# A change to a kernel

A Trainium2 kernel in Tile. Each change is traced through the code before it is run; then its result is given, and at the end why.

## The inputs

From the reference program:

~~~python
D_MODEL = 1024
BATCH = 1
SEQ = 1024
DEPTH = 1
DEC_BATCH = 1
DEC_SEQ = 32
PAST_LEN = 512
CHUNK = 64
N_META = 16
N_HEADS = 8
QK_NOPE = 128
QK_ROPE = 64
V_DIM = 128
QK_DIM = QK_NOPE + QK_ROPE
Q_LORA = 384
KV_LORA = 256
D_SSM = D_MODEL
SSM_GROUP = 16
N_GROUPS = D_SSM // SSM_GROUP
SSM_STATE = 64
D_FF = 4 * D_MODEL
Q_BLOCK = 128
ROPE_THETA = 10000.0
EPS = 1e-6
ATTN_SCALE = QK_DIM ** -0.5
NEG_INF = -1e30
O_KV = Q_LORA
O_KR = O_KV + KV_LORA
O_SSM = O_KR + QK_ROPE
O_GA = O_SSM + D_SSM
O_GB = O_GA + D_MODEL
IN_COLS = O_GB + D_MODEL
kernel_name = "mla_s5_gated_streaming_encoder_step"
~~~

The reference program's inputs, by name, type and shape:

~~~text
x_prompt: float32 [1, 1024, 1024]
x_sample: float32 [1, 32, 1024]
cache_latent: float32 [1, 1, 512, 256]
cache_krope: float32 [1, 1, 512, 64]
cache_meta_latent: float32 [1, 1, 16, 256]
cache_meta_krope: float32 [1, 1, 16, 64]
state_ssm_re: float32 [1, 1, 64, 64]
state_ssm_im: float32 [1, 1, 64, 64]
meta_tokens: float32 [16, 1024]
norm_mix: float32 [1, 1024]
w_in: float32 [1, 1024, 3776]
q_lora_norm: float32 [1, 384]
w_uq: float32 [1, 384, 8, 192]
q_nope_norm: float32 [1, 128]
q_rope_norm: float32 [1, 64]
kv_lora_norm: float32 [1, 256]
k_rope_norm: float32 [1, 64]
w_ukv: float32 [1, 256, 8, 256]
k_nope_norm: float32 [1, 128]
w_o_attn: float32 [1, 8, 128, 1024]
ssm_a_re: float32 [1, 64, 64]
ssm_a_im: float32 [1, 64, 64]
ssm_log_dt: float32 [1, 64]
ssm_b_re: float32 [1, 64, 64, 16]
ssm_b_im: float32 [1, 64, 64, 16]
ssm_c_re: float32 [1, 64, 16, 64]
ssm_c_im: float32 [1, 64, 16, 64]
ssm_d: float32 [1, 1024]
w_glu_v: float32 [1, 1024, 1024]
w_glu_g: float32 [1, 1024, 1024]
w_out: float32 [1, 1024, 1024]
norm_mlp: float32 [1, 1024]
w_mlp_up: float32 [1, 1024, 4096]
w_mlp_down: float32 [1, 4096, 1024]
~~~

## The kernel

This version passes the check below. Parts that the changes do not touch are left out, as marked.

~~~python
from contextlib import ExitStack
import math
import numpy as np
import concourse.bass as bass
import concourse.tile as tile
from concourse import mybir
from concourse._compat import with_exitstack
F32 = mybir.dt.float32
F32R = mybir.dt.float32r
BF16 = mybir.dt.bfloat16
I32 = mybir.dt.int32
AF = mybir.ActivationFunctionType
ALU = mybir.AluOpType
AX = mybir.AxisListType
PSUM = bass.MemoryType.PSUM
DRAM = bass.MemoryType.DRAM
D = 1024
SEQ = 1024
NM = 16
DS = 32
PAST = 512
H = 8
QL = 384
KL = 256
NQ = 704
T = 8
KC = 134
NT = T * KC
KQ = 132
NQT = T * KQ
CH = [(0, 358), (358, 358), (716, 356)]
CQ = [(0, 352), (352, 352), (704, 352)]
KEYS = 1616
K_EX = 1040
K_CA = 1104
NORM = ("vector","vector","vector")
G3 = [(0, 3), (3, 3), (6, 2)]
GQ = [(t0 * KQ, nt * KQ) for t0, nt in G3]
EPS = 1e-6
SCALE = 192 ** -0.5
NEG = -1e30
GELU_C = math.sqrt(2.0 / math.pi)
TWO_PI_HI = 6.28125
TWO_PI_LO = 2.0 * math.pi - 6.28125
ROUND = 12582912.0
# ... lines 46 to 61 left out
    ident = np.eye(128, dtype=np.float32)
# ... lines 63 to 68 left out
def tile_layer(ctx: ExitStack, tc: tile.TileContext, a: dict, o: list, dbg=None):
    nc = tc.nc
    dbg = dbg or {}
    cst = ctx.enter_context(tc.tile_pool(name="cst", bufs=1))
    wp = ctx.enter_context(tc.tile_pool(name="wp", bufs=2))
    dr = ctx.enter_context(tc.tile_pool(name="dr", bufs=1, space=DRAM))
    ident = cst.tile([128, 128], F32, name="ident")
    nc.sync.dma_start(ident, a["c_ident"])
    def dscr(name, n, shape=(128, NQT)):
        return [dr.tile(list(shape), F32, name=f"{name}{i}") for i in range(n)]
# ... lines 79 to 83 left out
    def put(name, idx, src):
        if name in dbg:
            nc.sync.dma_start(dbg[name][idx], src)
    def split(hi, lo, src, hi_eng, lo_eng):
        if hi_eng is nc.scalar:
            nc.scalar.activation(hi, src, AF.Copy)
        else:
            hi_eng.tensor_copy(hi, src)
        lo_eng.tensor_tensor(lo, src, hi.bitcast(F32), ALU.subtract)
# ... lines 93 to 96 left out
    class Weights:
        def __init__(self, units):
            self.units, self.raw, self.hl, self.n = units, {}, {}, 0
        def load(self, i):
            if i >= len(self.units) or i in self.raw or i in self.hl:
                return
            src, kt, m = self.units[i]
            raw = wp.tile([128, 1152], F32, tag="raw", name="raw", bufs=2)
            nc.sync.dma_start(
                raw[:, :kt * m].rearrange("p (k m) -> p k m", k=kt), src.rearrange("(k p) m -> p k m", p=128)
            )
            self.raw[i] = raw
        def split(self, i):
            if i >= len(self.units) or i in self.hl:
                return
            self.load(i)
            src, kt, m = self.units[i]
            n = kt * m
            raw = self.raw.pop(i)
            wh = wp.tile([128, 1152], F32R, tag="wh", name="wh")
            wl = wp.tile([128, 1152], F32R, tag="wl", name="wl")
            split(wh[:, :n], wl[:, :n], raw[:, :n], nc.scalar, nc.gpsimd)
            v = lambda t: t[:, :n].rearrange("p (k m) -> p k m", k=kt)
            self.hl[i] = (v(wh), v(wl))
        def get(self, split_ahead=True):
            i = self.n
            self.n += 1
            self.split(i)
            if split_ahead:
                self.load(i + 1)
                self.split(i + 1)
            self.load(i + 1)
            self.load(i + 2)
            return self.hl.pop(i)
    def col(w, m, M=128):
        return w[:, m * 128:m * 128 + M]
# ... lines 133 to 138 left out
        w0, M = (m * 128, 128 if m < 5 else 64) if kind == "z" else (NQ + 1024 * "uab".index(kind) + m * 128, 128)
# ... lines 140 to 144 left out
    NG, GK = 8, 4
# ... lines 146 to 149 left out
    for q in range(NG):
        if q + 1 < NG:
            units += ups(q + 1, [0])
        units += [(col(flat("w_mlp_down")[q * 512:(q + 1) * 512], m), GK, 128) for m in range(8)]
        if q + 1 < NG:
            units += ups(q + 1, range(1, GK))
    ws = Weights(units)
    def lin(pool, tag, wh, wl, xh, xl, kt, M=128, chunks=CQ):
        ps = [pool.tile([128, 512], F32, tag=tag, name=tag) for _ in chunks]
        for k in range(kt):
            for p, (w, x) in enumerate(((wh, xh), (wh, xl), (wl, xh))):
                for (c0, n), pt in zip(chunks, ps):
                    nc.tensor.matmul(
                        pt[:M, :n], lhsT=w[:, k, :], rhs=x(k, c0, n),
                        start=(k == 0 and p == 0), stop=(k == kt - 1 and p == 2),
                    )
        return [(c0, n, pt[:M, :n]) for (c0, n), pt in zip(chunks, ps)]
    def rsqrt(pool, v, shape, tag, cap=None):
        R, n = shape
        y, hv, t = (pool.tile([128, cap or n], F32, tag=tag + x, name=tag + x)[:R, :n] for x in "yht")
        e = nc.vector
        e.tensor_scalar(y.bitcast(I32), v.bitcast(I32), -0.5, float(0x5f3759df), op0=ALU.mult, op1=ALU.add)
        e.tensor_scalar(hv, v, -0.5, None, op0=ALU.mult)
        for _ in range(3):
            e.tensor_tensor(t, y, y, ALU.mult)
            e.tensor_tensor(t, t, hv, ALU.mult)
            e.scalar_tensor_tensor(y, t, 1.5, y, op0=ALU.add, op1=ALU.mult)
        return y
    def bcast(ap, n):
        return bass.AP(tensor=ap.tensor, offset=ap.offset, ap=[[0, n]] + [list(x) for x in ap.ap[1:]])
    x_p = a["x_prompt"].rearrange("o (k t) d -> t (o k) d", t=T)
    x_s = a["x_sample"].rearrange("o l d -> (o l) d")
    xes, ges = ExitStack(), ExitStack()
    xnp = xes.enter_context(tc.tile_pool(name="xn", bufs=1, side="right"))
    gps = ges.enter_context(tc.tile_pool(name="gps", bufs=5, space=PSUM))
    with tc.tile_pool(name="s5", bufs=1) as sp, tc.tile_pool(name="sps", bufs=3, space=PSUM) as sps:
        xh = xnp.tile([128, 8, NT], F32R, name="xh")
        xl = xnp.tile([128, 8, NT], F32R, name="xl")
        xfull = [lambda k, c0, n, x=x: x[:, k, c0:c0 + n] for x in (xh, xl)]
        xout = [lambda k, c0, n, x=x: x[:, k].rearrange("p (t c) -> p t c", t=T)[:, c0 // KQ:(c0 + n) // KQ, 0:KQ]
                for x in (xh, xl)]
        def finish(kind, m, M, outs, st):
            for c0, n, ps in outs:
                if kind in "ab":
                    nc.scalar.activation(st[:M, c0:c0 + n], ps, AF.Tanh, scale=0.5)
                else:
                    nc.scalar.activation(st[:M, c0:c0 + n], ps, AF.Copy)
        dst_d = {"u": u_d, "a": ta_d, "b": tb_d, "z": z_d}
        stage = [lambda: sp.tile([128, NT], F32, tag="gst", name="gst", bufs=2)]
        def run_unit(kind, m):
            wh, wl = ws.get()
            M = 64 if (kind, m) == ("z", 5) else 128
            st = stage[0]()
            if kind == "u" or (kind == "z" and m > 2):
                finish(kind, m, M, lin(gps, "acc", wh, wl, *xfull, 8, M, CH), st)
                nc.sync.dma_start(dst_d[kind][m][:M], st[:M])
            else:
                finish(kind, m, M, lin(gps, "acc", wh, wl, *xout, 8, M, GQ), st)
                nc.sync.dma_start(dst_d[kind][m][:, :NQT], st[:, :NQT])
        warm = sp.tile([128, 1], F32, name="warm")
        nc.vector.memset(warm, 0.0)
        nc.scalar.activation(warm, warm, AF.Square)
        gbc = sp.tile([128, D], F32, tag="Gs", name="gbc")
        nc.scalar.dma_start(gbc, bcast(a["norm_mix"], 128))
        X = {}
        spare = iter([("M", 2)] * 2 + [("U", 2)] * 2 + [("Y", 3)] * 3 + [("A", 1), ("Bt", 1)])
        def load_x(t):
            tag, bufs = next(spare)
            X[t] = sp.tile([128, D], F32, tag=tag, name="X", bufs=bufs)[:128 if t < 8 else 48]
            if t < 8:
                nc.sync.dma_start(X[t], x_p[t])
            else:
                nc.sync.dma_start(X[t][0:32], x_s)
                nc.sync.dma_start(X[t][32:48], a["meta_tokens"])
        groups = [(8, 0), (1, 2), (3, 4), (5, 6, 7)]
        for ts in groups:
            for t in ts:
                load_x(t)
            if ts[0] in (1, 3):
                ws.load(ts[0] // 2)
            n = len(ts)
            ss = sp.tile([128, 3], F32, tag="ss", name="ss", bufs=2)[:, :n]
            if ts[0] == 8:
                nc.vector.memset(ss, 1.0)
            for e, t in enumerate(ts):
                sq = sp.tile([128, D], F32, tag="clm", name="sq", bufs=2)
# ... lines 236 to 239 left out
            for e, t in enumerate(ts):
                R = X[t].shape[0]
# ... lines 242 to 246 left out
                if t < 8:
                    for q in range(2):
                        pt = sps.tile([128, 4, 128], F32, tag="sp", name="sp")
# ... lines 250 to 253 left out
                else:
                    pt = sps.tile([128, 8, 6, 8], F32, tag="sp", name="sp")
# ... lines 256 to 269 left out
        with ExitStack() as _:
            del w_units[:2]
            run_unit(*w_units.pop(0))
            def cmul(eng, outr, outi, ar, ai, br, bi, t1, t2, neg=False):
                eng.tensor_tensor(t1, ar, br, ALU.mult)
                eng.tensor_tensor(t2, ai, bi, ALU.mult)
                eng.tensor_tensor(outr, t1, t2, ALU.subtract)
                eng.tensor_tensor(t1, ar, bi, ALU.mult)
                eng.tensor_tensor(t2, ai, br, ALU.mult)
                if neg:
                    nc.vector.scalar_tensor_tensor(outi, t1, -1.0, t2, op0=ALU.mult, op1=ALU.subtract)
                else:
                    eng.tensor_tensor(outi, t1, t2, ALU.add)
            V = nc.vector
            ld = sp.tile([32, 5, 128], F32, name="ld")
# ... lines 285 to 288 left out
            ldt = sp.tile([32, 2, 1], F32, name="ldt")
            nc.sync.dma_start(ldt[:, :, 0], a["ssm_log_dt"].rearrange("o (gp g2) -> (o gp) g2", g2=2))
            V.tensor_copy(ld[:, 4].rearrange("p (a b) -> p a b", a=2), ldt.to_broadcast([32, 2, 64]))
            pp = sps.tile([128, 512], F32, tag="sp", name="sp")
            for q in range(5):
                nc.tensor.transpose(pp[:, 32 * q:32 * q + 32], ld[:, q], ident[:32, :32])
            prm = sp.tile([128, 5, 32], F32, name="prm")
            V.tensor_copy(prm, pp[:, :160].rearrange("p (a b) -> p a b", a=5))
            ar, ai, str_, sti = prm[:, 0], prm[:, 1], prm[:, 2], prm[:, 3]
            tmp = sp.tile([128, 12, 32], F32, name="tmp")
# ... lines 299 to 314 left out
            pw = sp.tile([128, 2, 9, 32], F32, name="pw")
            pc = sp.tile([128, 2, 4, 32], F32, name="pc")
# ... lines 317 to 320 left out
            P = lambda q: (pw[:, 0, q], pw[:, 1, q])
# ... lines 322 to 341 left out
            mg8 = sp.tile([128, 32, 1], F32, name="mg8")
# ... lines 343 to 345 left out
            ek = sp.tile([128, 2, 8, 32], F32, name="ek")
# ... lines 347 to 355 left out
            bb = sp.tile([128, 2, 32, 16], F32, tag="W", name="bb")
            for q, nme in enumerate(("ssm_b_re", "ssm_b_im")):
                nc.sync.dma_start(bb[:, q], a[nme].rearrange("o (gp g2) n c -> (o g2 n) gp c", g2=2))
            bt = sp.tile([128, 2, 32, 16], F32, tag="wxt", name="bt")
            fb = lambda x: x[:, :, None].to_broadcast([128, 32, 16])
            bbar = sp.tile([128, 2, 32, 16], F32, name="bbar")
            cmul(V, bbar[:, 0], bbar[:, 1], fb(fr), fb(fi), bb[:, 0], bb[:, 1], bt[:, 0], bt[:, 1])
            bd = sp.tile([128, 2, 4, 2, 16], F32, name="bd")
            V.memset(bd, 0.0)
            ctr = sp.tile([128, 2, 32, 16], F32, name="ctr")
            for q, nme in enumerate(("ssm_c_re", "ssm_c_im")):
                cl = sp.tile([128, 4, 2, 64], F32, tag="clt", name="cl")
# ... lines 368 to 371 left out
                pp = sps.tile([128, 512], F32, tag="sp", name="sp")
# ... lines 373 to 377 left out
            m16 = sp.tile([128, 16], F32, name="m16")
            nc.sync.dma_start(m16, a["c_m16"])
            dd = sp.tile([128, 8], F32, name="dd")
            ddr = sp.tile([8, 128], F32, name="ddr")
            nc.sync.dma_start(ddr, a["ssm_d"].rearrange("o (j p) -> (o j) p", p=128))
            pp = sps.tile([128, 512], F32, tag="sp", name="sp")
            nc.tensor.transpose(pp[:, 0:8], ddr, ident[:8, :8])
            V.tensor_copy(dd, pp[:, 0:8])
            ext = sp.tile([128, 15, 16], F32, name="ext")
            V.memset(ext[:, 0:7], 0.0)
            xs = sp.tile([128, 2, 4, 136], F32, name="xs")
            V.memset(xs[:, :, :, 0:1], 0.0)
            fin = sp.tile([128, 2, 32, 2], F32, name="fin")
            hold = {}
            def st0(j):
                gs = slice(4 * j, 4 * j + 4)
                U = sp.tile([128, 8, KC], F32, tag="U", name="U", bufs=2)
                for g in range(8):
                    nc.sync.dma_start(U[:, g], u_d[j][16 * g:16 * g + 16].rearrange("c (s k) -> s c k", s=T))
                tb = sp.tile([128, 2, 4, 136], F32, tag="tb", name="tb")
                tt = sp.tile([128, 2, 4, 64], F32, tag="tt", name="tt")
                G = nc.gpsimd
# ... lines 400 to 408 left out
                cl = sp.tile([128, 2, 4, 9, 16], F32, tag="clm", name="clm", bufs=2)
                ct = sp.tile([128, 2, 4, 9, 16], F32, tag="clt", name="clt")
                wx = sp.tile([128, 2, 4, 8, 16], F32, tag="wxt", name="wxt")
# ... lines 412 to 421 left out
            def st1(j):
                cl, wx = hold[j]["cl"], hold[j]["wx"]
                W = sp.tile([128, 2, 4, 128], F32, tag="W", name="W")
                for q in range(2):
                    pp = sps.tile([128, 4, 128], F32, tag="sp", name="sp")
# ... lines 427 to 433 left out
                pk = sps.tile([128, 512], F32, tag="sp", name="sp")
# ... lines 435 to 445 left out
                M = sp.tile([128, 8, 128], F32, tag="M", name="M", bufs=2)
# ... lines 447 to 450 left out
            def st2(j):
                gs = slice(4 * j, 4 * j + 4)
                U, tb, W = hold[j]["U"], hold[j]["tb"], hold[j]["W"]
                G = nc.gpsimd
                for g in range(4):
                    px = sps.tile([128, 512], F32, tag="sp", name="sp")
# ... lines 457 to 470 left out
                A = sp.tile([128, 2, 4, 136], F32, tag="A", name="A")
                Bt = sp.tile([128, 2, 4, 136], F32, tag="Bt", name="Bt")
                cosb = fl(tb)[:, 0:1].to_broadcast([128, 2, 544])
                sinb = fl(tb)[:, 1:2].to_broadcast([128, 2, 544])
                L = sp.tile([128, 4, 136], F32, tag="L", name="L")
# ... lines 476 to 482 left out
                Gs = sp.tile([128, 2, 4, 136], F32, tag="Gs", name="Gs")
# ... lines 484 to 488 left out
                hb = sp.tile([128, 2, 4, KQ], F32, tag="hb", name="hb")
# ... lines 490 to 496 left out
            def st3(j):
                hj = hold.pop(j)
                U, M, cl, hb = hj["U"], hj["M"], hj["cl"], hj["hb"]
                Y = sp.tile([128, 8, KQ], F32, tag="Y", name="Y", bufs=3)
                for gs in ((0, 2, 4), (1, 3, 5), (6,), (7,)):
                    py = sps.tile([128, 512], F32, tag="sp", name="sp")
# ... lines 503 to 516 left out
                yt = sp.tile([128, NQT], F32, tag="Y", name="yt", bufs=3)
                nc.sync.dma_start(yt, y_d[j])
                hold[j] = dict(yt=yt)
            def st4(j):
                yt = hold[j]["yt"]
                w = sp.tile([128, NQT], F32, tag="Y", name="gw", bufs=3)
                nc.scalar.activation(w, yt, AF.Square)
                V.tensor_scalar(w, w, GELU_C * 0.044715, GELU_C, op0=ALU.mult, op1=ALU.add)
                nc.gpsimd.tensor_tensor(w, w, yt, ALU.mult)
                hold[j]["w"] = w
            def st5(j):
                yt, w = hold[j]["yt"], hold[j]["w"]
                nc.scalar.activation(w, w, AF.Tanh)
                V.scalar_tensor_tensor(w, w, 1.0, yt, op0=ALU.add, op1=ALU.mult)
                nc.sync.dma_start(s_d[j], w)
                put("y", j, yt)
                put("s", j, w)
# ... lines 534 to 543 left out
            pp = sps.tile([128, 512], F32, tag="sp", name="sp")
# ... lines 545 to 547 left out
            fo = sp.tile([32, 4, 128], F32, name="fo")
# ... lines 549 to 554 left out
    with tc.tile_pool(name="gl", bufs=1) as gl, tc.tile_pool(name="prp", bufs=3, space=PSUM) as prp:
        sh = gl.tile([128, 8, NQT], F32R, name="sh")
        sl = gl.tile([128, 8, NQT], F32R, name="sl")
        def gst():
            return gl.tile([128, NT], F32, tag="st", name="st", bufs=3)
# ... lines 560 to 570 left out
        kr_es = ctx.enter_context(tc.tile_pool(name="kr", bufs=1, side="right"))
        es = ExitStack()
        atc = es.enter_context(tc.tile_pool(name="atc", bufs=1, side="right"))
        cqh = atc.tile([128, 3, NQT], F32R, name="cqh")
        cql = atc.tile([128, 3, NQT], F32R, name="cql")
        ckh = atc.tile([128, 2, 1600], F32R, name="ckh")
        ckl = atc.tile([128, 2, 1600], F32R, name="ckl")
        qc = atc.tile([128, 9, 64], F32, name="qc")
        qs_ = atc.tile([128, 9, 64], F32, name="qs_")
        gn = atc.tile([128, 128], F32, name="gn")
        krs = kr_es.tile([128, KEYS], F32R, name="krs")
        krl = kr_es.tile([64, KEYS], F32R, name="krl")
        mq = kr_es.tile([1, 128], BF16, name="mq")
        mk = kr_es.tile([1, 64], BF16, name="mk")
        mrow = kr_es.tile([1, 96], BF16, name="mrow")
        ones = gl.tile([128, 128], F32R, name="ones")
        gcol = gl.tile([128, 5], F32, name="gcol")
        cex = gl.tile([128, 2, 48], F32, name="cex")
        lat_o = o[2].rearrange("a b (k t) c -> t (a b k) c", t=T)
        def pp():
            return prp.tile([128, 512], F32, tag="pp", name="pp")
        def prep_init():
            onesf = gl.tile([128, 128], F32, tag="t0", name="onesf")
            nc.vector.memset(onesf, 1.0)
            nc.vector.tensor_copy(ones, onesf)
            grow = gl.tile([5, 128], F32, tag="t1", name="grow")
            nc.sync.dma_start(grow[0:3], a["q_lora_norm"].rearrange("o (m p) -> (o m) p", p=128))
            nc.sync.dma_start(grow[3:5], a["kv_lora_norm"].rearrange("o (m p) -> (o m) p", p=128))
            pt = pp()
            nc.tensor.transpose(pt[:, 0:5], grow, ident[:5, :5])
            nc.vector.tensor_copy(gcol, pt[:, 0:5])
        def prep_const():
# ... lines 603 to 609 left out
            gk = gl.tile([128, 128], F32, tag="t0", name="gk")
            nc.sync.dma_start(gk, bcast(a["k_nope_norm"], 128))
            nc.vector.tensor_tensor(gn, gn, gk, ALU.mult)
            rp = gl.tile([128, 2, 9, 64], F32, tag="pz", name="rp", bufs=1)
            nc.sync.dma_start(rp, a["c_rope"])
            gr = gl.tile([128, 64], F32, tag="t1", name="gr")
# ... lines 616 to 620 left out
        def prep_lat(seg, g):
# ... lines 622 to 624 left out
            z = gl.tile([128, 3, 402], F32, tag="pz", name="pz", bufs=1)[:, :nm, :n]
            sq = gl.tile([128, 402], F32, tag="psq", name="psq")[:, :n]
            ac = gl.tile([128, 402], F32, tag="pac", name="pac")[:, :n]
# ... lines 628 to 632 left out
            hi = gl.tile([128, 402], F32R, tag="phi", name="phi")[:, :n]
            lo = gl.tile([128, 402], F32R, tag="plo", name="plo")[:, :n]
# ... lines 635 to 649 left out
            for t in range(nt):
# ... lines 651 to 653 left out
                ot = gl.tile([128, KL], F32, tag="plat", name="plat", bufs=2)
# ... lines 655 to 660 left out
            if g == 2:
# ... lines 662 to 664 left out
                ot = gl.tile([128, KL], F32, tag="plat", name="plat", bufs=2)
# ... lines 666 to 669 left out
        kn = gl.tile([128, 9, 64], F32, name="kn")
        def prep_kr1():
# ... lines 672 to 678 left out
            ze = gl.tile([64, 48], F32, tag="t0", name="ze")
# ... lines 680 to 686 left out
            sq = gl.tile([128, 9, 64], F32, tag="ksq", name="ksq")
            nc.scalar.activation(sq, kn, AF.Square, scale=0.125)
            ms = gl.tile([128, 9], F32, tag="kms", name="kms")
# ... lines 690 to 692 left out
            rope = gl.tile([128, 2, 9, 64], F32, tag="pz", name="rope", bufs=1)
            nc.sync.dma_start(rope, a["c_ropet"])
            gkr = gl.tile([128, 64], F32, tag="t1", name="gkr")
# ... lines 696 to 706 left out
        def kr_put(pt, R, dsts):
            for d in dsts:
                h_, l_ = d(krs), d(krl)
                nc.scalar.activation(h_, pt[:, :R], AF.Copy)
                nc.vector.tensor_tensor(l_, pt[0:64, :R], d(krs)[0:64].bitcast(F32), ALU.subtract)
        def dup_tr(src, R):
            dup = gl.tile([128, 2, 64], F32, tag="dup", name="dup", bufs=2)[:R]
            nc.gpsimd.tensor_copy(dup, src[:, None, :].to_broadcast([R, 2, 64]))
            pt = pp()
            nc.tensor.transpose(pt[:, :R], dup.rearrange("p a b -> p (a b)"), ident[:R, :R])
            return pt
        def prep_kr2(ts):
            for t in ts:
                if t < 8:
                    pt = dup_tr(kn[:, t], 128)
                    kr_put(pt, 128, [lambda x: x[:, 16:1040].rearrange("p (c t) -> p t c", t=T)[:, t, :]])
                else:
                    pt = dup_tr(kn[:48, 8], 48)
                    kr_put(pt, 48, [lambda x: x[:, K_EX:K_EX + 48]])
                    kr_put(pt, 16, [lambda x: x[:, 0:16]])
        def prep_cache(i):
            R = 128 if i < 4 else 16
            zc = gl.tile([128, KL], F32, tag="plat", name="zc", bufs=2)[:R]
            zr = gl.tile([128, 64], F32, tag="t1", name="zr")[:R]
# ... lines 731 to 750 left out
        def prep():
            if preps:
                for f, *x in preps.pop(0):
                    f(*x)
        for m in range(8):
# ... lines 756 to 763 left out
            for c0, n, ps in lin(gps, "acc", wh, wl, shk, slk, 8):
                c = slice(c0, c0 + n)
                nc.vector.scalar_tensor_tensor(tg[:, c], tg[:, c], 1.0, ps, op0=ALU.add, op1=ALU.mult)
            nc.vector.scalar_tensor_tensor(tg, tbt, 1.0, tg, op0=ALU.add, op1=ALU.mult)
            nc.sync.dma_start(e2_d[m], tg)
            prep()
    ges.close()
    with tc.tile_pool(name="at", bufs=1) as at, tc.tile_pool(name="aps", bufs=1, space=PSUM) as aps:
        kth = at.tile([128, 2, KEYS], F32R, name="kth")
        ktl = at.tile([128, 2, KEYS], F32R, name="ktl")
        vt = [at.tile([128, 2, 2, 128], F32R, name=f"vt{i}") for i in range(14)]
        vtile = lambda p, kt: vt[13 if kt == 8 and p % 2 else kt]
        rr = {}
        def load_o(hi, lo, q, h):
            nc.sync.dma_start(lo[:, q].bitcast(F32), o_d[h])
            split(hi[:, q], lo[:, q], lo[:, q].bitcast(F32), nc.scalar, nc.vector)
        def pj():
            return aps.tile([128, 512], F32, tag="pj", name="pj", bufs=3)
        with tc.tile_pool(name="aw", bufs=2) as aw:
            wq_h, wk_h, qhold, pend = {}, {}, {}, {}
            G = nc.gpsimd
            def weights_k(p):
                if p < 4:
                    wk_h[p] = ws.get(split_ahead=False)
            def weights_q(p):
                if p < 4:
                    wq_h[p] = ws.get(split_ahead=False)
            def key0(kt):
                return 16 + 128 * kt if kt < 8 else (K_EX if kt == 8 else K_CA + 128 * (kt - 9))
            def rsqrt_pool(v, R, n):
                y, hv, t = (aw.tile([128, 4], F32, tag="gk" + x, name="gk" + x)[:R, :n] for x in "yht")
                G.tensor_scalar(y.bitcast(I32), v.bitcast(I32), -0.5, float(0x5f3759df), op0=ALU.mult, op1=ALU.add)
                G.tensor_scalar(hv, v, -0.5, None, op0=ALU.mult)
                for _ in range(3):
                    G.tensor_tensor(t, y, y, ALU.mult)
                    G.tensor_tensor(t, t, hv, ALU.mult)
                    G.tensor_scalar(t, t, 1.5, None, op0=ALU.add)
                    G.tensor_tensor(y, y, t, ALU.mult)
                return y
            def k1(p, kts, early=False):
# ... lines 804 to 806 left out
                E = nc.vector if early else G
                R = 64 if kts[0] == 8 else 128
                st = {}
                def one(e, kt):
                    kh, kl = wk_h[p]
                    if e == 0:
                        st["ms"] = aw.tile([128, 4], F32, tag="kms", name="kms")[:R, :2 * n]
                        if early:
                            st["kn"] = aw.tile([128, 1040], F32, tag="S", name="ke", bufs=5)[:, :512].rearrange(
                                "p (a b c) -> p a b c", a=2, b=2)[:R]
                        else:
                            st["kn"] = aw.tile([128, 2, 2, 128], F32, tag="kn", name="kn")[:R]
# ... lines 819 to 830 left out
                    for h in range(2):
                        sq = aw.tile([128, 128], F32, tag="ksq", name="ksq", bufs=1)[:R]
                        nc.scalar.activation(sq, kn[:, e, h], AF.Square, scale=128 ** -0.5,
                                             accum_out=ms[:, 2 * e + h:2 * e + h + 1])
                def stats():
                    ms, kn = st["ms"], st["kn"][:, :n]
                    E.tensor_scalar(ms, ms, EPS, None, op0=ALU.add)
                    rs = rsqrt(aw, ms, [R, 2 * n], "gk", 4) if early else rsqrt_pool(ms, R, 2 * n)
                    rs = rs.rearrange("p (e h) -> p e h", h=2)
                    E.tensor_tensor(kn, kn, rs[:, :, :, None].to_broadcast([R, n, 2, 128]), ALU.mult)
                    pend["k", p, kts[0]] = st["kn"]
                return [(lambda e=e, kt=kt: one(e, kt)) for e, kt in enumerate(kts)] + [stats]
            def k2(p, kts):
# ... lines 844 to 846 left out
                R = 64 if kts[0] == 8 else 128
                def go():
                    kn = pend.pop(("k", p, kts[0]))
                    pt = pj().rearrange("p (h e r) -> p h e r", h=2, e=2)
                    for h in range(2):
                        for e in range(n):
                            nc.tensor.transpose(pt[:, h, e, :R], kn[:, e, h], ident[:R, :R])
                    k0 = key0(kts[0])
                    src = pt.rearrange("p h e r -> p h (e r)")[:, :, :n * R] if n == 2 else pt[:, :, 0, :R]
                    split(kth[:, :, k0:k0 + n * R], ktl[:, :, k0:k0 + n * R], src, nc.scalar, nc.vector)
                    if kts[0] == 8:
                        split(kth[:, :, 0:16], ktl[:, :, 0:16], pt[:, :, 0, :16], nc.scalar, nc.vector)
                return [go]
            def q1(p, ts):
# ... lines 861 to 864 left out
                R = 128 if i0 < 8 else 32
                st = {}
                def one(e, i):
                    uqh, uql = wq_h[p]
                    if e == 0:
                        st["m3"] = aw.tile([128, 4, 3], F32, tag="qm3", name="qm3")[:R, :2 * n]
                        st["qt"] = aw.tile([128, 2, 2, 2, 128], F32, tag="qt", name="qt", bufs=1)[:R]
                        st["rr"] = aw.tile([128, 2, 2, 64], F32, tag="rr", name="rr", bufs=1)[:R]
# ... lines 873 to 880 left out
                    sq = aw.tile([128, 6, 64], F32, tag="qsq", name="qsq", bufs=1)[:R]
                    nc.scalar.activation(sq.rearrange("p a c -> p (a c)"), ps[:R, :384], AF.Square, scale=128 ** -0.5)
                    nc.vector.tensor_reduce(st["m3"][:, 2 * e:2 * e + 2].rearrange("p a b -> p (a b)"), sq, AX.X, ALU.add)
                def stats():
                    m3, qt, rr = st["m3"], st["qt"], st["rr"][:, 0:n]
                    ms = aw.tile([128, 8], F32, tag="qms", name="qms")[:R, :4 * n]
# ... lines 887 to 898 left out
                    r2 = aw.tile([128, 2, 2, 64], F32, tag="r2", name="r2", bufs=1)[:R, 0:n]
# ... lines 900 to 907 left out
            def q2(p, ts):
                if p > 3:
                    return []
                R = 128 if ts[0] < 8 else 32
                def one(e, i):
# ... lines 913 to 917 left out
                    qh = aw.tile([128, 2, 2, 128], F32R, tag="qh", name="qh", bufs=4)
                    ql = aw.tile([128, 2, 128], F32R, tag="ql", name="ql", bufs=4)
# ... lines 920 to 929 left out
            def scores(p, h, i, k0, n, R, out, norm):
# ... lines 931 to 934 left out
                def chunk(c):
                    qh, ql = qhold[p, i]
                    if c == 0:
                        st["S"] = aw.tile([128, 1040], F32, tag="S", name="S", bufs=5)
                        st["mx"] = aw.tile([128, 4], F32, tag="mx", name="mx", bufs=4)[:R]
# ... lines 940 to 943 left out
                    ps = aps.tile([128, 512], F32, tag="S", name="Sp", bufs=2)
# ... lines 945 to 961 left out
                    sm = aw.tile([128, 4], F32, tag="sm", name="sm", bufs=4)[:R]
# ... lines 963 to 973 left out
            def unit_a(u):
                p, m, h = u
                if p > 3:
                    return []
                pend["S", u] = out = []
                if m == 4:
                    return scores(p, h, 8, K_EX, 576, 32, out, NORM[2])
                return [s for b in range(2)
                        for s in scores(p, h, 2 * m + b, 0, 128 * (2 * m + b + 1) + 16, 128, out, NORM[b])]
            def unit_b(u):
                p, m, h = u
                if p > 3:
                    return []
                return extra_b(u) if m == 4 else pv_b(u)
            def pv_b(u):
# ... lines 989 to 991 left out
                def group(g):
                    Ss = pend["S", u]
                    if g == 0:
                        st["po"] = aps.tile([128, 512], F32, tag="po", name="po", bufs=1)
                    pt = aps.tile([128, 2, 256], F32, tag="pt", name="pt", bufs=2)
                    ph = aw.tile([128, 2, 256], F32R, tag="ph", name="ph", bufs=2)
                    pl = aw.tile([128, 2, 256], F32R, tag="pl", name="pl", bufs=2)
# ... lines 999 to 1012 left out
                    st["groups"].append([(vtile(p, kt)[:, h, w], x[:, e]) for e, kt in enumerate(kts)
                                         for w, x in ((0, ph), (0, pl), (1, ph))])
                def meta():
                    Ss = pend["S", u]
                    pm = aps.tile([128, 2, 256], F32, tag="pt", name="pt", bufs=2)
                    for b in range(2):
                        nc.tensor.transpose(pm[0:16, 0, 128 * b:128 * b + 128], Ss[b][:, 0:16], ident)
                    mh = aw.tile([16, 256], F32R, tag="mh", name="mh", bufs=1)
                    ml = aw.tile([16, 256], F32R, tag="ml", name="ml", bufs=1)
                    split(mh, ml, pm[0:16, 0], nc.scalar, nc.vector)
                    st["groups"].append([(vtile(p, 8)[0:16, h, w], x) for w, x in ((0, mh), (0, ml), (1, mh))])
                def mm(last):
# ... lines 1025 to 1029 left out
                    if last:
                        oh = aw.tile([128, T, 32], F32, tag="oh", name="oh", bufs=2)
# ... lines 1032 to 1038 left out
                N_ = len(prod)
# ... lines 1040 to 1045 left out
            def extra_b(u):
                p, m, h = u
                st = {}
                def tr():
                    S = pend.pop(("S", u))[0]
                    pt = aps.tile([128, 512], F32, tag="pt", name="pt", bufs=2)
                    for e in range(5):
                        R = 64 if e == 0 else 128
                        c0 = 0 if e == 0 else 64 + 128 * (e - 1)
                        nc.tensor.transpose(pt[:R, 32 * e:32 * e + 32], S[:32, c0:c0 + R], ident[:32, :32])
                    ph = aw.tile([128, 160], F32R, tag="ph", name="peh")
                    pl = aw.tile([128, 160], F32R, tag="pl", name="pel")
                    split(ph[:64, 0:32], pl[:64, 0:32], pt[:64, 0:32], nc.scalar, nc.vector)
                    split(ph[:, 32:160], pl[:, 32:160], pt[:, 32:160], nc.scalar, nc.vector)
                    st["p"] = (ph, pl)
                def mm():
                    po = aps.tile([128, 512], F32, tag="po", name="po", bufs=1)
                    for e in range(5):
                        R = 64 if e == 0 else 128
                        for q, x in enumerate(st["p"]):
                            nc.tensor.matmul(po[:32, :256], lhsT=x[:R, 32 * e:32 * e + 32],
                                             rhs=vtile(p, 8 + e)[:R, h].rearrange("p a b -> p (a b)"),
                                             start=(e == 0 and q == 0), stop=(e == 4 and q == 1))
                    oe = aw.tile([32, 128], F32, tag="oe", name="oe", bufs=1)
                    nc.scalar.activation(oe, po[:32, 0:128], AF.Copy)
                    nc.vector.tensor_tensor(oe, oe, po[:32, 128:256], ALU.add)
                    st["oe"] = oe
                def back():
                    pt = aps.tile([128, 512], F32, tag="pt", name="pt", bufs=2)
                    nc.tensor.transpose(pt[:, 0:32], st["oe"], ident[:32, :32])
                    oh = aw.tile([128, T, 32], F32, tag="oh", name="oh", bufs=2)
                    nc.scalar.activation(oh[:, :, 0:4].rearrange("p t c -> p c t"),
                                         pt[:, 0:32].rearrange("p (c t) -> p c t", t=T), AF.Copy)
                    nc.sync.dma_start(
                        o_d[2 * p + h].rearrange("p (t c) -> p t c", t=T)[:, :, 128:132], oh[:, :, 0:4])
                return [tr, mm, back]
            def merge(*streams):
                ev = []
                for w, (lo, hi, steps) in enumerate(streams):
                    for q, s in enumerate(steps):
                        ev.append((lo + (hi - lo) * (q + 0.5) / len(steps), w, q, s))
                for *_, s in sorted(ev, key=lambda x: x[:3]):
                    s()
# ... lines 1089 to 1097 left out
            for p in range(4):
                U = [(p, m, h) for m in (4, 3, 2, 1, 0) for h in range(2)] + [(p + 1, 4, 0)]
                N = p + 1
                E, M_, L_ = (0., .4), (.3, .7), (.5, 1.)
# ... lines 1102 to 1113 left out
                for k in range(10):
                    if p == 3 and k == 7:
                        es.close()
                        rr["a"] = ctx.enter_context(tc.tile_pool(name="ra", bufs=1, side="right"))
                        rr["ha"] = rr["a"].tile([128, 6, NQT], F32R, name="ha")
                        rr["la"] = rr["a"].tile([128, 6, NQT], F32R, name="la")
                        for h in range(6):
                            load_o(rr["ha"], rr["la"], h, h)
                    if p == 3 and k == 8:
                        ws.split(ws.n)
                    if k == 1 and p:
                        weights_k(N)
# ... lines 1126 to 1128 left out
    rp_ = ctx.enter_context(tc.tile_pool(name="rr", bufs=1, side="right"))
    rhb = rp_.tile([128, 2, NQT], F32R, name="rhb")
    rlb = rp_.tile([128, 2, NQT], F32R, name="rlb")
    rstd = rp_.tile([128, NQT], F32, name="rstd")
    g2 = rp_.tile([128, 8], F32, name="g2")
    rh = lambda k, c0, n: (rr["ha"][:, k] if k < 6 else rhb[:, k - 6])[:, c0:c0 + n]
    rl = lambda k, c0, n: (rr["la"][:, k] if k < 6 else rlb[:, k - 6])[:, c0:c0 + n]
    st_ = ctx.enter_context(tc.tile_pool(name="stt", bufs=1))
    acp = ctx.enter_context(tc.tile_pool(name="acp", bufs=6, space=PSUM))
    tpp = ctx.enter_context(tc.tile_pool(name="tpp", bufs=2, space=PSUM))
    for h in (6, 7):
        load_o(rhb, rlb, h - 6, h)
    with tc.tile_pool(name="mg", bufs=1) as mg:
        g2r = mg.tile([8, 128], F32, name="g2r")
        nc.sync.dma_start(g2r, a["norm_mlp"].rearrange("o (j p) -> (o j) p", p=128))
        pp = tpp.tile([128, 512], F32, tag="tp", name="tp")
        nc.tensor.transpose(pp[:, 0:8], g2r, ident[:8, :8])
        nc.vector.tensor_copy(g2, pp[:, 0:8])
        mh_ = mg.tile([128, 8, NQT], F32R, name="mh_")
        ml_ = mg.tile([128, 8, NQT], F32R, name="ml_")
        for m in range(8):
            wh, wl = ws.get()
            tat = mg.tile([128, NQT], F32, tag="st", name="st", bufs=3)
            nc.sync.dma_start(tat, ta_d[m])
            e2t = mg.tile([128, NQT], F32, tag="st", name="st", bufs=3)
            nc.sync.dma_start(e2t, e2_d[m])
            for c0, n, ps in lin(acp, "acc", wh, wl, rh, rl, 8):
                c = slice(c0, c0 + n)
                nc.vector.scalar_tensor_tensor(tat[:, c], tat[:, c], 1.0, ps, op0=ALU.add, op1=ALU.mult)
                nc.vector.scalar_tensor_tensor(tat[:, c], e2t[:, c], 0.5, tat[:, c], op0=ALU.mult, op1=ALU.add)
                split(mh_[:, m, c], ml_[:, m, c], tat[:, c], nc.scalar, nc.vector)
        sqa = rstd
        for m in range(8):
            wh, wl = ws.get()
            h2 = mg.tile([128, NQT], F32, tag="st", name="st", bufs=3)
            hv = h2.rearrange("p (t c) -> p t c", t=T)
            for q in range(2):
                xm = mg.tile([128, 4, 128], F32, tag="xm", name="xm", bufs=1)
                for t in range(4):
                    nc.sync.dma_start(xm[:, t], x_p[4 * q + t][:, m * 128:(m + 1) * 128])
                pt = tpp.tile([128, 4, 128], F32, tag="tp", name="tp")
# ... lines 1170 to 1172 left out
            xe = mg.tile([32, 128], F32, tag="xe", name="xe", bufs=1)
            nc.sync.dma_start(xe, x_s[:, m * 128:(m + 1) * 128])
            pt = tpp.tile([128, 512], F32, tag="tp", name="tp")
            nc.tensor.transpose(pt[:, 0:32], xe, ident[:32, :32])
            nc.scalar.activation(
                h2.rearrange("p (t c) -> p c t", t=T)[:, 128:132, :],
                pt[:, 0:32].rearrange("p (c t) -> p c t", t=T), AF.Copy,
            )
            for c0, n, ps in lin(acp, "acc", wh, wl, lambda k, c0, n: mh_[:, k, c0:c0 + n], lambda k, c0, n: ml_[:, k, c0:c0 + n], 8):
                c = slice(c0, c0 + n)
                nc.vector.scalar_tensor_tensor(h2[:, c], ps, 0.5, h2[:, c], op0=ALU.mult, op1=ALU.add)
                nc.scalar.activation(rh(m, c0, n), h2[:, c], AF.Copy, scale=g2[:, m:m + 1])
                nc.vector.scalar_tensor_tensor(rl(m, c0, n), h2[:, c], g2[:, m:m + 1], rh(m, c0, n).bitcast(F32),
                                               op0=ALU.mult, op1=ALU.subtract)
            nc.sync.dma_start(h_d[m], h2)
# ... lines 1188 to 1190 left out
            else:
                sq = mg.tile([128, NQT], F32, tag="sq", name="sq", bufs=1)
                nc.scalar.activation(sq, h2, AF.Square, scale=1.0 / 32.0)
                nc.vector.tensor_tensor(sqa, sqa, sq, ALU.add)
    one = st_.tile([128, 1], F32, name="one")
    nc.vector.memset(one, 1.0)
    pt = tpp.tile([128, 512], F32, tag="tp", name="tp")
    blk = [(128 * i, min(128, NQT - 128 * i)) for i in range(9)]
    for i, (c0, n) in enumerate(blk):
        nc.tensor.matmul(pt[:n, i:i + 1], lhsT=sqa[:, c0:c0 + n], rhs=one, start=True, stop=True)
    ms = st_.tile([128, 9], F32, name="ms")
# ... lines 1202 to 1205 left out
    for g in range(3):
        pt = tpp.tile([128, 512], F32, tag="tp", name="tp")
        b = blk[4 * g:4 * g + 4]
        for c0, n in b:
# ... lines 1210 to 1214 left out
    with tc.tile_pool(name="ml", bufs=1) as ml:
        yacc = ml.tile([128, 8, NQT], F32, name="yacc")
# ... lines 1217 to 1219 left out
        def up(f):
            wh, wl = ws.get()
            ah = ml.tile([128, NQT], F32R, tag="ah", name="ah", bufs=5)
            al = ml.tile([128, NQT], F32R, tag="al", name="al", bufs=5)
            for c0, n, ps in lin(acp, "acc", wh, wl, rh, rl, 8):
                c = slice(c0, c0 + n)
                t = ml.tile([128, 352], F32, tag="t", name="t", bufs=2)[:, :n]
                nc.vector.scalar_tensor_tensor(t, ps, 0.0, rstd[:, c], op0=ALU.max, op1=ALU.mult)
                nc.scalar.activation(t, t, AF.Square)
                split(ah[:, c], al[:, c], t, nc.scalar, nc.vector)
            ring[f] = (ah, al)
        y_o = o[0].rearrange("b (k t) d -> (b k) t d", t=T)
        y_s = o[1].rearrange("b l d -> (b l) d")
        def down(q):
            for m in range(8):
                wh, wl = ws.get()
                fs = [ring[q * GK + k] for k in range(GK)]
                for c0, n, ps in lin(acp, "acc", wh, wl, lambda k, c0, n: fs[k][0][:, c0:c0 + n], lambda k, c0, n: fs[k][1][:, c0:c0 + n], GK):
                    c = slice(c0, c0 + n)
                    nc.vector.tensor_tensor(yacc[:, m, c], ps, yacc[:, m, c], ALU.add)
                if q == NG - 1:
                    yv = yacc[:, m].rearrange("p (t c) -> p t c", t=T)
                    for b in range(2):
                        pt = tpp.tile([128, 4, 128], F32, tag="tp", name="tp")
                        for t in range(4):
                            nc.tensor.transpose(pt[:, t], yv[:, 4 * b + t, 0:128], ident)
                        yo = ml.tile([128, 4, 128], F32, tag="yo", name="yo", bufs=2)
                        nc.scalar.activation(yo, pt, AF.Copy)
                        nc.sync.dma_start(y_o[:, 4 * b:4 * b + 4, m * 128:(m + 1) * 128], yo)
                    pt = tpp.tile([128, 4, 128], F32, tag="tp", name="tp")
                    ys = ml.tile([128, 32], F32, tag="ys", name="ys")
# ... lines 1251 to 1255 left out
                    yo = ml.tile([128, 4, 128], F32, tag="yo", name="yo", bufs=2)
# ... lines 1257 to 1267 left out
_INS = ['x_prompt', 'x_sample', 'cache_latent', 'cache_krope', 'cache_meta_latent', 'cache_meta_krope',
# ... lines 1269 to 1272 left out
_OUTS = [(1, 1024, 1024), (1, 32, 1024), (1, 1, 1024, 256), (1, 1, 1024, 64), (1, 1, 16, 256), (1, 1, 16, 64),
         (1, 1, 64, 64), (1, 1, 64, 64), (1, 1, 32, 256), (1, 1, 32, 64), (1, 1, 64, 64), (1, 1, 64, 64)]
def kernel(**inputs):
# ... lines 1276 to 1279 left out
    arrays, args, outs = {}, {}, []
    host = {n: np.ascontiguousarray(inputs[n]) for n in _INS}
    host.update(consts())
    for name, x in host.items():
        arrays[f"in_{name}_dram"] = x
        args[name] = nc.dram_tensor(f"in_{name}_dram", x.shape, mybir.dt.from_np(x.dtype), kind="ExternalInput").ap()
    for i, shape in enumerate(_OUTS):
        outs.append(nc.dram_tensor(f"out_{i}_dram", shape, F32, kind="ExternalOutput").ap())
# ... lines 1288 to 1292 left out
~~~

## The check

Each version is built for the chip and then run in the instruction-level simulator with its race detector on. The run must end, and the outputs must be finite and agree with the reference within bounds. A version can fail by a data race, a semaphore race, a deadlock, NaN or inf, wrong values, a read of memory that it has not written, or a refusal by the build. The simulator fills memory that was never written with NaN and refuses most reads of bytes that still belong to an earlier tile. Tile gives a tile its slot at its first write; tiles of one tag take their slots in the order in which the code first writes them, while other ready work may be reordered; a deadlock over slots is found when the kernel is built.

## Change 1, to the kernel above

~~~diff
--- before.py
+++ after.py
@@ -73,7 +73,6 @@
     wp = ctx.enter_context(tc.tile_pool(name="wp", bufs=2))
     dr = ctx.enter_context(tc.tile_pool(name="dr", bufs=1, space=DRAM))
     ident = cst.tile([128, 128], F32, name="ident")
-    nc.sync.dma_start(ident, a["c_ident"])
     def dscr(name, n, shape=(128, NQT)):
         return [dr.tile(list(shape), F32, name=f"{name}{i}") for i in range(n)]
     u_d, y_d, s_d = dscr("ud", 8, (128, NT)), dscr("yd", 8), dscr("sd", 8)
@@ -154,9 +153,8 @@
         if q + 1 < NG:
             units += ups(q + 1, range(1, GK))
     ws = Weights(units)
-    def lin(pool, tag, wh, wl, xh, xl, kt, M=128, chunks=CQ):
-        ps = [pool.tile([128, 512], F32, tag=tag, name=tag) for _ in chunks]
-        for k in range(kt):
+    def lin_part(ps, wh, wl, xh, xl, ks, kt, M, chunks):
+        for k in ks:
             for p, (w, x) in enumerate(((wh, xh), (wh, xl), (wl, xh))):
                 for (c0, n), pt in zip(chunks, ps):
                     nc.tensor.matmul(
@@ -164,6 +162,9 @@
                         start=(k == 0 and p == 0), stop=(k == kt - 1 and p == 2),
                     )
         return [(c0, n, pt[:M, :n]) for (c0, n), pt in zip(chunks, ps)]
+    def lin(pool, tag, wh, wl, xh, xl, kt, M=128, chunks=CQ):
+        ps = [pool.tile([128, 512], F32, tag=tag, name=tag) for _ in chunks]
+        return lin_part(ps, wh, wl, xh, xl, range(kt), kt, M, chunks)
     def rsqrt(pool, v, shape, tag, cap=None):
         R, n = shape
         y, hv, t = (pool.tile([128, cap or n], F32, tag=tag + x, name=tag + x)[:R, :n] for x in "yht")
@@ -210,7 +211,6 @@
         nc.vector.memset(warm, 0.0)
         nc.scalar.activation(warm, warm, AF.Square)
         gbc = sp.tile([128, D], F32, tag="Gs", name="gbc")
-        nc.scalar.dma_start(gbc, bcast(a["norm_mix"], 128))
         X = {}
         spare = iter([("M", 2)] * 2 + [("U", 2)] * 2 + [("Y", 3)] * 3 + [("A", 1), ("Bt", 1)])
         def load_x(t):
@@ -221,12 +221,15 @@
             else:
                 nc.sync.dma_start(X[t][0:32], x_s)
                 nc.sync.dma_start(X[t][32:48], a["meta_tokens"])
-        groups = [(8, 0), (1, 2), (3, 4), (5, 6, 7)]
+        groups = [(0,), (8, 1), (2, 3), (4, 5), (6, 7)]
         for ts in groups:
             for t in ts:
                 load_x(t)
-            if ts[0] in (1, 3):
-                ws.load(ts[0] // 2)
+                if t == 0:
+                    nc.scalar.dma_start(gbc, bcast(a["norm_mix"], 128))
+                    nc.sync.dma_start(ident, a["c_ident"])
+            if ts[0] in (2, 4):
+                ws.load(ts[0] // 2 - 1)
             n = len(ts)
             ss = sp.tile([128, 3], F32, tag="ss", name="ss", bufs=2)[:, :n]
             if ts[0] == 8:
@@ -768,6 +771,7 @@
             nc.sync.dma_start(e2_d[m], tg)
             prep()
     ges.close()
+    pjp = ctx.enter_context(tc.tile_pool(name="pjp", bufs=3, space=PSUM))
     with tc.tile_pool(name="at", bufs=1) as at, tc.tile_pool(name="aps", bufs=1, space=PSUM) as aps:
         kth = at.tile([128, 2, KEYS], F32R, name="kth")
         ktl = at.tile([128, 2, KEYS], F32R, name="ktl")
@@ -776,9 +780,9 @@
         rr = {}
         def load_o(hi, lo, q, h):
             nc.sync.dma_start(lo[:, q].bitcast(F32), o_d[h])
-            split(hi[:, q], lo[:, q], lo[:, q].bitcast(F32), nc.scalar, nc.vector)
+            split(hi[:, q], lo[:, q], lo[:, q].bitcast(F32), nc.scalar, nc.gpsimd if h < 6 else nc.vector)
         def pj():
-            return aps.tile([128, 512], F32, tag="pj", name="pj", bufs=3)
+            return pjp.tile([128, 512], F32, tag="pj", name="pj")
         with tc.tile_pool(name="aw", bufs=2) as aw:
             wq_h, wk_h, qhold, pend = {}, {}, {}, {}
             G = nc.gpsimd
@@ -1126,6 +1130,10 @@
                     if k == 5:
                         weights_q(N)
                     merge((0., .6, unit_a(U[k + 1])), (.05, 1., unit_b(U[k])), *slots[k])
+            wo0 = ws.get(split_ahead=False)
+            part = lambda q: lambda k, c0, n: rr["hl"[q] + "a"][:, k, c0:c0 + n]
+            ps0 = [pj() for _ in CQ]
+            lin_part(ps0, *wo0, part(0), part(1), range(6), 8, 128, CQ)
     rp_ = ctx.enter_context(tc.tile_pool(name="rr", bufs=1, side="right"))
     rhb = rp_.tile([128, 2, NQT], F32R, name="rhb")
     rlb = rp_.tile([128, 2, NQT], F32R, name="rlb")
@@ -1134,7 +1142,11 @@
     rh = lambda k, c0, n: (rr["ha"][:, k] if k < 6 else rhb[:, k - 6])[:, c0:c0 + n]
     rl = lambda k, c0, n: (rr["la"][:, k] if k < 6 else rlb[:, k - 6])[:, c0:c0 + n]
     st_ = ctx.enter_context(tc.tile_pool(name="stt", bufs=1))
-    acp = ctx.enter_context(tc.tile_pool(name="acp", bufs=6, space=PSUM))
+    acp = ctx.enter_context(tc.tile_pool(name="acp", bufs=3, space=PSUM))
+    turn = [0]
+    def lin2(*x):
+        turn[0] ^= 1
+        return lin(*((acp, "acc") if turn[0] else (pjp, "pj")), *x)
     tpp = ctx.enter_context(tc.tile_pool(name="tpp", bufs=2, space=PSUM))
     for h in (6, 7):
         load_o(rhb, rlb, h - 6, h)
@@ -1147,12 +1159,16 @@
         mh_ = mg.tile([128, 8, NQT], F32R, name="mh_")
         ml_ = mg.tile([128, 8, NQT], F32R, name="ml_")
         for m in range(8):
-            wh, wl = ws.get()
+            wh, wl = ws.get() if m else wo0
             tat = mg.tile([128, NQT], F32, tag="st", name="st", bufs=3)
             nc.sync.dma_start(tat, ta_d[m])
             e2t = mg.tile([128, NQT], F32, tag="st", name="st", bufs=3)
             nc.sync.dma_start(e2t, e2_d[m])
-            for c0, n, ps in lin(acp, "acc", wh, wl, rh, rl, 8):
+            if m:
+                outs = lin2(wh, wl, rh, rl, 8)
+            else:
+                outs = lin_part(ps0, wh, wl, rh, rl, (6, 7), 8, 128, CQ)
+            for c0, n, ps in outs:
                 c = slice(c0, c0 + n)
                 nc.vector.scalar_tensor_tensor(tat[:, c], tat[:, c], 1.0, ps, op0=ALU.add, op1=ALU.mult)
                 nc.vector.scalar_tensor_tensor(tat[:, c], e2t[:, c], 0.5, tat[:, c], op0=ALU.mult, op1=ALU.add)
@@ -1178,7 +1194,7 @@
                 h2.rearrange("p (t c) -> p c t", t=T)[:, 128:132, :],
                 pt[:, 0:32].rearrange("p (c t) -> p c t", t=T), AF.Copy,
             )
-            for c0, n, ps in lin(acp, "acc", wh, wl, lambda k, c0, n: mh_[:, k, c0:c0 + n], lambda k, c0, n: ml_[:, k, c0:c0 + n], 8):
+            for c0, n, ps in lin2(wh, wl, lambda k, c0, n: mh_[:, k, c0:c0 + n], lambda k, c0, n: ml_[:, k, c0:c0 + n], 8):
                 c = slice(c0, c0 + n)
                 nc.vector.scalar_tensor_tensor(h2[:, c], ps, 0.5, h2[:, c], op0=ALU.mult, op1=ALU.add)
                 nc.scalar.activation(rh(m, c0, n), h2[:, c], AF.Copy, scale=g2[:, m:m + 1])
@@ -1221,7 +1237,7 @@
             wh, wl = ws.get()
             ah = ml.tile([128, NQT], F32R, tag="ah", name="ah", bufs=5)
             al = ml.tile([128, NQT], F32R, tag="al", name="al", bufs=5)
-            for c0, n, ps in lin(acp, "acc", wh, wl, rh, rl, 8):
+            for c0, n, ps in lin2(wh, wl, rh, rl, 8):
                 c = slice(c0, c0 + n)
                 t = ml.tile([128, 352], F32, tag="t", name="t", bufs=2)[:, :n]
                 nc.vector.scalar_tensor_tensor(t, ps, 0.0, rstd[:, c], op0=ALU.max, op1=ALU.mult)
@@ -1234,7 +1250,7 @@
             for m in range(8):
                 wh, wl = ws.get()
                 fs = [ring[q * GK + k] for k in range(GK)]
-                for c0, n, ps in lin(acp, "acc", wh, wl, lambda k, c0, n: fs[k][0][:, c0:c0 + n], lambda k, c0, n: fs[k][1][:, c0:c0 + n], GK):
+                for c0, n, ps in lin2(wh, wl, lambda k, c0, n: fs[k][0][:, c0:c0 + n], lambda k, c0, n: fs[k][1][:, c0:c0 + n], GK):
                     c = slice(c0, c0 + n)
                     nc.vector.tensor_tensor(yacc[:, m, c], ps, yacc[:, m, c], ALU.add)
                 if q == NG - 1:
~~~

### Trace

1. The diff, hunk by hunk.
 - The `ident` load leaves the top of the layer.
 - `lin` is cut into `lin_part` (matmuls over a range `ks`, on given PSUM tiles) and a wrapper.
 - The `gbc` load leaves its place. `groups` becomes `(0,), (8, 1), (2, 3), (4, 5), (6, 7)`. Both loads are issued after `load_x(0)`. The `ws.load` trigger moves to groups 2 and 4.
 - `pjp`, a 3-bank PSUM pool, opens on `ctx` after `ges.close()`.
 - `load_o` uses `nc.gpsimd` for heads 0 to 5. `pj()` draws from `pjp`.
 - After the attention loop: `wo0`, `part`, `ps0`, and matmuls for k 0 to 5.
 - `acp` shrinks from 6 to 3 banks. `lin2` alternates `acp`/`acc` with `pjp`/`pj`.
 - Merge m = 0 uses `wo0` and finishes k 6 and 7. Four `lin` calls become `lin2`.

2. Is `ident` or `gbc` read before it is written? In trip one `ts = (0,)`, so `load_x(0)` runs, `t == 0` holds, and both loads are issued before the norm and transpose lines of that group. The printed transposes into `pt` all follow inside the group loop or later. Tile orders each reader after the DMA it depends on. The weight splits take no `ident`. Closed on the printed lines; lines 79–83, 93–96, 236–239 and 242–246 are left out.

3. Do the `spare` tags still fit the new order? Tiles are taken as 0→M, 8→M, 1→U, 2→U, 3, 4, 5→Y, 6→A, 7→Bt: nine entries for nine tiles, none used past its `bufs`. The old order began 8, 0, and those two were both M as well. Tile 8 still slices to 48 rows, filled by rows 0:32 and 32:48.

4. Does the statistics tile meet rows never written? Only tile 8 has fewer than 128 rows, and its group is still the one with `ts[0] == 8`, so `nc.vector.memset(ss, 1.0)` covers both columns of `(8, 1)`. Group `(0,)` has n = 1 and is filled by a full tile; the others have n = 2, inside the width of 3. The tag `ss` has two slots, and readers of an old one come earlier in the code.

5. Weight prefetch: `ts[0] = 2` gives `2 // 2 - 1 = 0` and 4 gives 1. The old trips gave 0 and 1. The same units go into the two `raw` slots, and `load` skips a unit already held. Any code keyed to a group index in lines 256–269 is not visible; nothing is assumed of it.

6. Does `lin_part` preserve the flags? Through `lin`, `range(kt)` gives the same loop. Split over 0..5 and 6, 7 with `kt = 8`, `start` fires at k = 0, p = 0 only and `stop` at k = 7, p = 2 only. Each of the three chunks owns a bank of 512 fp32 columns and uses 352. The Trainium skill's PSUM page says a `first_mm` clears written-bits for the whole bank on the quadrants it touches, so a second starting group in one of those banks would break the open sum. Which instructions run while `ps0` is open? The `g2r` transpose goes to `tpp`, another bank, and no other `pj` tile is written until `lin2`. The bits survive until k = 6.

7. PSUM totals. At `pjp`'s opening `gps` and `prp` are closed. During attention: `pjp` 3, S 2, po 1, pt 2, which is 8 banks. After `aps` closes: `pjp` 3 + `acp` 3 + `tpp` 2 = 8. Nesting is last-in first-out: `pjp` entered `ctx` before `acp` and `tpp`, and `aps` lies inside it.

8. Can `ps0` starve? It takes all three `pj` slots. Earlier holders are projection tiles, whose printed readers (`split` in `k2`, for example) precede it in code; for p = 4, `weights_k` and `weights_q` do nothing and `unit_a` returns `[]`. The release of `ps0` comes from the m = 0 `scalar_tensor_tensor` reads. m = 1: `turn` becomes 1, so `acp`. m = 2: `turn` 0, so `pjp`, after m = 0 in code. The sequence goes on alternating, three banks each, and every evacuation is written before the second-next call. No cycle.

9. Weight slots around `wo0`. At p = 3, k = 8, `ws.split(ws.n)` has already split this unit i. `get(split_ahead=False)` finds it in `hl`, finds raw i+1 already held, loads raw i+2 (two slots in all), and pops it. Merge m = 1 calls `get()`: split i+1 takes the second `wh`/`wl` slot, then split i+2 needs the slot of `wo0`. Its last readers are the m = 0 matmuls for k 6 and 7, earlier in the code. Then the load of i+3 reuses a `raw` slot whose split is already written. The order of units is unchanged, since m = 0 no longer calls `get`. Loop `m = 7` and the next phase see the same index as before.

10. Operands of the early matmuls. `"hl"[q] + "a"` gives `"ha"` for 0 and `"la"` for 1; both tiles are [128, 6, 1056], and `range(6)` stays inside. They are filled at p = 3, k = 7 by `load_o(..., h, h)` for h 0 to 5. Do the `o_d` heads 0 to 5 exist by then? Head 2p + h for p 0 to 2 finishes in earlier passes of the loop; the `unit_b(U[k])` steps run at each k from 0 to 9 within the same p. The right-side pool lives on `ctx`, so it outlasts `aw`.

11. Is the GpSimd subtraction legal? `lo`, `src` and `hi` are all SBUF, so the skill's bar on PSUM for that engine is not met, and the engine writes `wl` as F32R in `Weights.split` already under the same form. `lo` is overwritten in place, element for element. The ScalarE copy reads `lo` before and writes `hi`, which the subtraction reads; both edges are seen by Tile as tile accesses. VectorE sharing the port pair only delays.

12. Second half, m = 0: `rh` and `rl` for k = 6, 7 pick `rhb[:, 0]` and `rhb[:, 1]`, written by the `load_o` calls for heads 6 and 7 before this loop. `outs` has the triple form `(c0, n, pt)`. `lin2(wh, wl, xh, xl, 8)` fills `lin`'s arguments in order; `GK` in `down` lands on `kt`. The default `M` and `CQ` match the earlier calls. The up-projection's `ah` and `al` rings are untouched.

13. Nothing found leads to failure. The riskiest new access is the accumulation in `ps0` kept open across the change of pools; it is closed by `pjp` living on `ctx` and by the single `start=(k == 0 and p == 0)`. The unprinted rest of the norm loop leaves some doubt about the reordered groups. The forecast is that the version will pass.

Verdict before the run: it passes the check (chance of passing: 88 in 100).

### Result

The version passed the check.

## Why change 1 passed

A near version read memory that it had not written, or went out of bounds:

~~~text
RuntimeError: Attempt to read data for sbuf tensor gbc_159 (id: 10) accessed memory that's uninitialized
~~~

From that version to this one:

~~~diff
--- before.py
+++ after.py
@@ -227,7 +227,6 @@
                 load_x(t)
                 if t == 0:
+                    nc.scalar.dma_start(gbc, bcast(a["norm_mix"], 128))
                     nc.sync.dma_start(ident, a["c_ident"])
-                if t == 8:
-                    nc.sync.dma_start(gbc, bcast(a["norm_mix"], 128))
             if ts[0] in (2, 4):
                 ws.load(ts[0] // 2 - 1)
~~~

The new `groups = [(0,), (8, 1), (2, 3), (4, 5), (6, 7)]` is easiest to break at `gbc`, the broadcast norm weight. Tile 0 now makes up the first group alone, so `gbc` must have a writer in the code before that group's norm lines. The line `nc.scalar.dma_start(gbc, bcast(a["norm_mix"], 128))` stands under `if t == 0:`, inside the load loop of trip one, and supplies it.

The near version loaded `gbc` under `if t == 8:`. That first holds in trip two, after the statements for group `(0,)`. Its message says that `gbc_159` was read while uninitialized, which fits a read by group `(0,)`. The reader is likely a norm line that is left out, since the message names no instruction.

The deciding rule comes from the code's order and the message: a dependency can only tie a read to a write already traced, and a load written later does not supply the earlier read. The near diff also moves the load from `nc.sync` to `nc.scalar`. That alone would not cure the fault, because the queue does not change which statement comes first; a scalar load kept under `t == 8` was not run.

In the kernel before the change, the `gbc` load stood ahead of the group loop.

On a chip. No chip run of this version is shown, and a pass in the simulator leaves that open.

The trace in hindsight. The forecast was right. Step 2 decided it: `load_x(0)` runs in trip one, `t == 0` holds, and both loads precede the group's norm and transpose lines. One step is false in a detail: step 12 says that `rh` and `rl` both pick from `rhb`, while `rl` picks `rlb[:, 0]` and `rlb[:, 1]`. The line `load_o(rhb, rlb, h - 6, h)` fills both tiles, so the conclusion of that step holds. Step 2 could not see the reader of `gbc`, which lies in left-out lines; the near version's message confirms that such a read exists. Step 5 left open any code keyed to a group index in the left-out lines, and step 13 kept a doubt about the reordered groups; the pass settles both for the simulator. Step 13 named the open sum in `ps0` as the riskiest access, but the near version's run shows nothing about it.

To carry over. When a loop's groups are reordered and a one-time load is moved under a condition on the loop item, check that the condition holds in or before the first trip that reads the loaded tile, and before that read in the code.
